# A change to a kernel

A Trainium2 kernel in Tile. Each change is traced through the code before it is run; then its result is given, and at the end why.

## The inputs

From the reference program:

~~~python
D_MODEL = 1024
BATCH = 1
SEQ = 2048
DEPTH = 1
N_MIXERS = 4
MIXER_WIDTH = D_MODEL // 4
D_MIX = N_MIXERS * MIXER_WIDTH
SGU_HEADS = 4
SGU_CHUNK = 128
S5_GROUP = 16
S5_GROUPS = MIXER_WIDTH // S5_GROUP
S5_STATE = 64
S5_DT_MIN = 1e-3
S5_DT_MAX = 1e-1
LRU_HEADS = 4
LRU_CONV = 4
LRU_C = 8.0
FOX_HEADS = 4
FOX_HEAD_DIM = MIXER_WIDTH // FOX_HEADS
ATTN_BLOCK = 128
D_FF = 4 * D_MODEL
RMS_EPS = 1e-6
D_IN_PROJ = 8 * MIXER_WIDTH + FOX_HEADS
kernel_name = "hybrid_parallel_heads_sgu_s5_rglru_fox"
_first_inputs = setup_inputs
_narrow_inputs = setup_inputs
~~~

The reference program's inputs, by name, type and shape:

~~~text
x: float32 [1, 2048, 1024]
norm1_g: float32 [1, 1024]
w_in: float32 [1, 1024, 2052]
sgu_norm_g: float32 [1, 256]
sgu_w: float32 [1, 4, 128, 128]
sgu_b: float32 [1, 4, 128]
s5_lambda_re: float32 [1, 16, 64]
s5_lambda_im: float32 [1, 16, 64]
s5_log_dt: float32 [1, 16]
s5_b_re: float32 [1, 16, 64, 16]
s5_b_im: float32 [1, 16, 64, 16]
s5_c_re: float32 [1, 16, 16, 64]
s5_c_im: float32 [1, 16, 16, 64]
s5_d: float32 [1, 256]
s5_glu_w: float32 [1, 256, 256]
s5_glu_b: float32 [1, 256]
lru_conv_w: float32 [1, 4, 256]
lru_conv_b: float32 [1, 256]
lru_wa: float32 [1, 4, 64, 64]
lru_ba: float32 [1, 4, 64]
lru_wx: float32 [1, 4, 64, 64]
lru_bx: float32 [1, 4, 64]
lru_lambda: float32 [1, 256]
fox_fgate_b: float32 [1, 4]
mix_norm_g: float32 [1, 1024]
w_out: float32 [1, 1024, 1024]
norm2_g: float32 [1, 1024]
w_mlp_in: float32 [1, 1024, 4096]
w_mlp_out: float32 [1, 4096, 1024]
final_g: float32 [1024]
~~~

## The kernel

This version passes the check below. Parts that the changes do not touch are left out, as marked.

~~~python
from contextlib import ExitStack
import concourse.bass as bass
import concourse.tile as tile
from concourse import mybir
F32 = mybir.dt.float32
F32R = mybir.dt.float32r
BF16 = mybir.dt.bfloat16
I32 = mybir.dt.int32
AF = mybir.ActivationFunctionType
ALU = mybir.AluOpType
AX = mybir.AxisListType
PSUM = bass.MemoryType.PSUM
DRAM = bass.MemoryType.DRAM
ADD, SUB, MUL, MAX = ALU.add, ALU.subtract, ALU.mult, ALU.max
EPS = 1e-6
SP, ACT, DVE, POOL = (getattr(mybir.EngineType, n) for n in ("SP", "Activation", "DVE", "Pool"))
def rsqrt_(nc, pool, out, ss, inv_n, nm, eng=None):
    shp = list(ss.shape)
    m = pool.tile(shp, F32, tag=nm + "m", name=nm + "m")
    y = pool.tile(shp, F32, tag=nm + "y", name=nm + "y")
    t = pool.tile(shp, F32, tag=nm + "t", name=nm + "t")
    v = nc.vector
# ... lines 23 to 36 left out
def behind(tc, eng):
    ins = next(i for i in reversed(tc.nc.cur_bb.bb.instructions) if i.engine == eng)
    return tc.issue_after(ins)
def transpose(nc, out, in_, ident):
    nc.tensor.transpose(out=out, in_=in_, identity=ident)
def split(nc, hi, lo, src, eng=None):
    nc.scalar.copy(out=hi, in_=src)
    if eng is not None:
        eng.tensor_tensor(out=lo, in0=src, in1=hi.bitcast(F32), op=SUB)
        return
    nc.vector.tensor_tensor(out=lo, in0=src, in1=hi.bitcast(F32), op=SUB)
def transpose_split(nc, ps, ident, h_tiles, g_col, hiT, loT, ncol=8):
    for k in range(ncol):
        pt = ps.tile([128, 512], F32, tag="tp", name="tp")
        for j, h in enumerate(h_tiles):
            transpose(nc, out=pt[:, j * 128:(j + 1) * 128], in_=h[:, k * 128:(k + 1) * 128], ident=ident)
        nc.scalar.activation(out=hiT[:, k, :], in_=pt, func=AF.Copy, scale=g_col[:, k:k + 1])
        nc.vector.scalar_tensor_tensor(out=loT[:, k, :], in0=pt, scalar=g_col[:, k:k + 1],
                                       in1=hiT[:, k, :].bitcast(F32), op0=MUL, op1=SUB)
        yield
class Small:
    def __init__(self, nc, pool, shape, nm):
        self.nc, self.pool, self.shape, self.nm, self.n = nc, pool, list(shape), nm, 0
    def t(self, dt=F32):
        self.n += 1
        nm = f"{self.nm}{self.n}"
        return self.pool.tile(self.shape, dt, tag=nm, name=nm)
    def tt(self, a, b, op, out=None):
        out = self.t() if out is None else out
        self.nc.vector.tensor_tensor(out=out, in0=a, in1=b, op=op)
        return out
    def ts(self, a, s1, op0, s2=None, op1=None, out=None):
        out = self.t() if out is None else out
        if op1 is None:
            self.nc.vector.tensor_scalar(out=out, in0=a, scalar1=s1, scalar2=None, op0=op0)
        else:
            self.nc.vector.tensor_scalar(out=out, in0=a, scalar1=s1, scalar2=s2, op0=op0, op1=op1)
        return out
    def stt(self, a, s, b, op0, op1, out=None):
        out = self.t() if out is None else out
        self.nc.vector.scalar_tensor_tensor(out=out, in0=a, scalar=s, in1=b, op0=op0, op1=op1)
        return out
    def exp(self, x):
        MAGIC = 12582912.0
# ... lines 81 to 106 left out
    def cos_sin(self, th):
        MAGIC = 12582912.0
# ... lines 109 to 113 left out
        PI = 3.1415925
# ... lines 115 to 123 left out
    def cmul(self, a, b):
        ar, ai = a
        br, bi = b
        re, im, t = self.t(), self.t(), self.t()
        self.tt(ar, br, MUL, out=re)
        self.tt(ai, bi, MUL, out=t)
        self.tt(re, t, SUB, out=re)
        self.tt(ar, bi, MUL, out=im)
        self.tt(ai, br, MUL, out=t)
        self.tt(im, t, ADD, out=im)
        return re, im
    def unit(self, a):
        q = self.tt(a[0], a[0], MUL)
        t = self.tt(a[1], a[1], MUL)
        self.tt(q, t, ADD, out=q)
        self.ts(q, -0.5, MUL, 1.5, ADD, out=q)
        return self.tt(a[0], q, MUL), self.tt(a[1], q, MUL)
def row_bcast(nc, pool, src, n, nm):
    t = pool.tile([128, n], F32, tag=nm, name=nm)
    nc.sync.dma_start(out=t, in_=src.partition_broadcast(128))
    return t
def col(nc, pool, src, n, nm):
    t = pool.tile([128, n], F32, tag=nm, name=nm)
    nc.sync.dma_start(out=t, in_=src.rearrange("(k p) -> p k", p=128), allow_slow_non_contiguous=True)
    return t
class Clock:
    def __init__(self):
        self.t, self.last, self.later, self.fill, self.rate, self.due = 0.0, 0.0, [], iter(()), 0.0, 0.0
    def after(self, dt, fn, *a):
        self.later.append((self.t + dt, fn, a))
    def set_fill(self, gen, rate):
        self.fill, self.rate, self.due = gen, rate, 0.0
    def add(self, dt):
        self.t += dt
        if self.t - self.last >= 1.2:
            self.tick()
# ... lines 160 to 172 left out
    def flush(self):
        while self.later:
            n = len(self.later)
            self.t += 1.3
            self.tick()
    def run_fill(self, until):
        for _ in self.fill:
            self.t += 1.28
            self.last = self.t
            self.tick()
            if until():
                return
    def drain(self):
        for _ in self.fill:
            pass
class Banks:
    def use(self, pool, tag):
        self.pool, self.tag = pool, tag
    def tile(self, shape, dt, tag, name):
        return self.pool.tile(shape, dt, tag=self.tag, name=name)
RSETUP, RSTAGE = 0.25, 1.3
NRAW = 3
G0 = (1, 1, 1, 1)
R0, R1 = 1.2, 1.3
LF = 6.5
IDLE = ("c0", "c1", "xc0", "xc1", "sq")
QA, QS = (SP,), ()
AFTER = (mybir.EngineType.DVE,)
LC1, LC2, LA2, LA3 = 6.0, 21.0, 6.0, 9.0
def z_phase(tc, cst, A, S, T, ck, right, s5ps, setup, rows, stage, forget):
    nc = tc.nc
    D = 1024
    NQ = T // 512
    NH = NQ // 2
    MMT = 1 / 2.4e3
    ident = cst["ident"]
    with ExitStack() as es:
        mine = ExitStack()
        P = lambda n, b, **k: es.enter_context(tc.tile_pool(name=n, bufs=b, reuse_waits="tile", **k))
        R = lambda n, b, **k: mine.enter_context(tc.tile_pool(name=n, bufs=b, reuse_waits="tile", side="right", **k))
# ... lines 213 to 222 left out
        xp = early.enter_context(tc.tile_pool(name="z_x", bufs=4, reuse_waits="tile", side="right"))
# ... lines 224 to 227 left out
        K = {}
        def consts_c():
            cw = one.tile([128, 4, 2], F32, tag="cw", name="cw")
# ... lines 231 to 239 left out
            s2 = one.tile([128, 2], F32, tag="s2", name="s2")
            sp = Small(nc, one, [128, 2], "lsp").softplus_neg(lam)
            nc.vector.tensor_scalar(out=s2, in0=sp, scalar1=-2.0, scalar2=None, op0=MUL)
            wg = one.tile([128, 2, 2, 128], F32, tag="wg", name="wg")
# ... lines 244 to 249 left out
        def consts_a():
            K["sg_g"] = row_bcast(nc, one, A["sgu_norm_g"][0], 256, "sgg")
            wsr = mp.tile([128, 4, 128], F32, tag="c1", name="wsr")
            nc.sync.dma_start(out=wsr, in_=A["sgu_w"][0].rearrange("h t s -> t h s"))
            bsT = one.tile([128, 4], F32, tag="bsT", name="bsT")
            nc.sync.dma_start(out=bsT, in_=A["sgu_b"][0].rearrange("h t -> t h"), allow_slow_non_contiguous=True)
            K["bsT"] = bsT
            ck.after(4.0, consts_a2, wsr)
        def consts_a2(wsr):
            wsT = one.tile([128, 4, 128], F32, tag="wsT", name="wsT")
            wps = ps_m.tile([128, 4, 128], F32, tag="m", name="wps")
            for h in range(4):
                transpose(nc, out=wps[:, h, :], in_=wsr[:, h, :], ident=ident)
            nc.vector.tensor_copy(out=wsT, in_=wps)
            nc.gpsimd.affine_select(out=wsT, in_=wsT, pattern=[[0, 4], [1, 128]], compare_op=ALU.is_ge, fill=0.0,
                                    base=0, channel_multiplier=-1)
            K["wsT"] = wsT
        win = A["w_in"][0]
        W = 256
        COLS = dict(cx=[(3 * W, 256)], gb=[(4 * W, 256), (2 * W, 256)], vf=[(7 * W, 260)], k=[(6 * W, 256)],
                    q=[(5 * W, 256)], uv=[(0, 512)])
        def quiet(fn, engines):
            with ExitStack() as e:
                for eng in engines:
                    e.enter_context(behind(tc, eng))
                return fn()
        def load(nm, shared=False, after=None):
            return quiet(lambda: load_(nm, shared), AFTER if after is None else after)
        def load_(nm, shared):
# ... lines 279 to 281 left out
            for i, k0 in enumerate(range(0, 8, kper)):
                wh = wp.tile([128, kper, n], F32R, tag="wh", name="wh")
                wl = wp.tile([128, kper, n], F32R, tag="wl", name="wl")
                if shared and i < len(IDLE):
                    raw = mp.tile([128, 512], F32, tag=IDLE[i], name="raw0")[:, 0:n].rearrange("p (k f) -> p k f", k=1)
                elif rp:
                    raw = rp[0].tile([128, kper, n], F32, tag="raw", name="raw")
                else:
                    if i % 2 == 0:
                        two = st.tile([128, 2, 512], F32, tag="gg", name="raws")
# ... lines 292 to 309 left out
        def prep(qi, groups=(4,)):
            hl = hp.tile([128, 2, 8, 512], F32R, tag="hl", name="hl")
            hTs[qi] = hl[:, 0], hl[:, 1]
            hi, lo = hTs[qi]
            ss = sm.tile([128, 4], F32, tag="ss", name="ss")
            rs = sm.tile([128, 4], F32, tag="rs", name="rs")
            for n, batch in enumerate(groups):
                j0 = sum(groups[:n])
                xs = {}
                for j in range(j0, j0 + batch):
                    xt = xp.tile([128, D], F32, tag="x", name="x")
                    nc.sync.dma_start(out=xt, in_=A["x"][0, qi * 512 + j * 128:qi * 512 + (j + 1) * 128, :])
                    jk = mp.tile([128, D], BF16, tag="jk", name="jk")
# ... lines 323 to 331 left out
                for j in range(j0, j0 + batch):
                    sl = slice(j * 128, (j + 1) * 128)
                    for k0 in (0, 4):
                        pt = ps_m.tile([128, 4, 128], F32, tag="m", name="tp")
# ... lines 336 to 340 left out
                    state["tiles"] = qi * 4 + j + 1
                    yield
        def mm_tok(hT, j, ws):
            n = ws[0][0].shape[-1]
            pz = ps_z.tile([128, n], F32, tag="z", name="z")
            hi, lo = hT
            sl = slice(j * 128, (j + 1) * 128)
            for k in range(8):
                wh, wl = ws[k]
                nc.tensor.matmul(pz, lhsT=hi[:, k, sl], rhs=wh, start=(k == 0), stop=False)
                nc.tensor.matmul(pz, lhsT=hi[:, k, sl], rhs=wl, start=False, stop=False)
                nc.tensor.matmul(pz, lhsT=lo[:, k, sl], rhs=wh, start=False, stop=(k == 7))
                ck.add(3 * n * MMT)
            return pz
        def mm_ch(hT, b, ws):
            pz = ps_z.tile([128, 512], F32, tag="z", name="z")
            hi, lo = hT
            sl = slice(b * 128, (b + 1) * 128)
            for k in range(8):
                wh, wl = ws[k]
                nc.tensor.matmul(pz, lhsT=wh[:, sl], rhs=hi[:, k, :], start=(k == 0), stop=False)
                nc.tensor.matmul(pz, lhsT=wh[:, sl], rhs=lo[:, k, :], start=False, stop=False)
                nc.tensor.matmul(pz, lhsT=wl[:, sl], rhs=hi[:, k, :], start=False, stop=(k == 7))
                ck.add(3 * 512 * MMT)
            return pz
        def conv(qi, b, pz):
            cx = mp.tile([128, 3 + 512], F32, tag="cx", name="cx")
# ... lines 368 to 372 left out
            tail = sm.tile([128, 3], F32, tag=f"ct{b}", name=f"ct{b}")
            nc.gpsimd.tensor_copy(out=tail, in_=cx[:, 512:515])
            state["cx", b] = tail
            xc = mp.tile([128, 512], F32, tag=f"xc{b}", name=f"xc{b}")
# ... lines 377 to 382 left out
        def mix_c1(qi, b, xc):
            gs = []
            for gi, bias in ((0, K["ba"]), (1, K["bx"])):
                pg = ps_m.tile([128, 512], F32, tag="m", name="pg")
                nc.tensor.matmul(pg, lhsT=K["wg"][:, gi, b, :], rhs=xc, start=True, stop=True)
                g = mp.tile([128, 512], F32, tag=f"c{gi}", name=f"c{gi}")
# ... lines 389 to 394 left out
            rc = mp.tile([128, 3 + 512], F32, tag="cx", name="rc")[:, 0:512]
            nc.gpsimd.tensor_scalar(out=rc, in0=r, scalar1=-1.0, scalar2=1.0, op0=MUL, op1=ADD)
            nc.vector.reciprocal(out=rc, in_=rc)
            sq = mp.tile([128, 512], F32, tag="sq", name="sq")
# ... lines 399 to 403 left out
            h = mp.tile([128, 512], F32, tag=f"xc{b}", name=f"h{b}")
            init = 0.0 if qi == 0 else state["h", b]
            nc.vector.tensor_tensor_scan(out=h, data0=a, data1=sq, initial=init, op0=MUL, op1=ADD)
            ht = sm.tile([128, 1], F32, tag=f"ht{b}", name=f"ht{b}")
# ... lines 408 to 410 left out
        def scale_rows(qi, c0, y, nm):
            ss = sm.tile([128, 4], F32, tag=nm + "ss", name=nm + "ss")
            rs = sm.tile([128, 4], F32, tag=nm + "rs", name=nm + "rs")
            for j in range(4):
                jk = mpa.tile([128, 256], BF16, tag="jka", name="jka")
                nc.scalar.activation(out=jk, in_=y[:, j, :], func=AF.Square, accum_out=ss[:, j:j + 1])
            rsqrt_(nc, sm, rs, ss, 1.0 / 256, nm, nc.gpsimd)
            for j in range(4):
                nc.gpsimd.tensor_scalar(out=y[:, j, :], in0=y[:, j, :], scalar1=rs[:, j:j + 1], scalar2=1.0,
                                        op0=MUL, op1=MUL)
            nc.gpsimd.dma_start(out=S["ys"][qi * 512:(qi + 1) * 512, c0:c0 + 256].rearrange("(j p) f -> p j f", p=128), in_=y)
        def mix_c2(qi, gg, j):
            hs = state["hs", qi]
            ph = ps_m.tile([128, 256], F32, tag="m", name="ph")
            for b in range(2):
                transpose(nc, out=ph[:, b * 128:(b + 1) * 128], in_=hs[b][:, j * 128:(j + 1) * 128], ident=ident)
            nc.vector.tensor_tensor(out=gg[:, j, :], in0=ph, in1=gg[:, j, :], op=MUL)
            if j == 3:
                scale_rows(qi, 512, gg, "nc")
        def mix_a2(qi, uvs, h):
            y = uvs[:, :, 0:256]
            pm = ps_m.tile([128, 4, 64], F32, tag="m", name="pm")
            nc.tensor.matmul(pm, lhsT=K["wsT"][:, h, :], rhs=uvs[:, :, 256 + h * 64:320 + h * 64], start=True, stop=True)
            nc.vector.scalar_tensor_tensor(out=y[:, :, h * 64:(h + 1) * 64], in0=pm, scalar=K["bsT"][:, h:h + 1],
                                           in1=uvs[:, :, h * 64:(h + 1) * 64], op0=ADD, op1=MUL)
            if h == 3:
                scale_rows(qi, 0, y, "ny")
        def use(qi, nm, ws):
            hT = hTs[qi]
            tsl = slice(qi * 512, (qi + 1) * 512)
            if nm == "cx":
                for b in range(2):
                    xc = conv(qi, b, mm_ch(hT, b, ws))
                    ck.after(LC1, mix_c1, qi, b, xc)
                gg = state["gg", qi]
                for j in range(4):
                    ck.after(LC2 + 1.3 * j, mix_c2, qi, gg, j)
            elif nm in ("q", "k"):
                qk = 0 if nm == "q" else 1
                sc = 0.125 if nm == "q" else 1.0
                for b in range(2):
                    pz = mm_ch(hT, b, ws)
                    hi = st.tile([128, 512], F32R, tag="qh", name="qh")
                    lo = st.tile([128, 512], F32R, tag="ql", name="ql")
                    nc.scalar.activation(out=hi, in_=pz, func=AF.Copy, scale=sc)
                    nc.vector.scalar_tensor_tensor(out=lo, in0=pz, scalar=sc, in1=hi.bitcast(F32), op0=MUL, op1=SUB)
                    for s, t, e in ((0, hi, nc.scalar), (1, lo, nc.gpsimd)):
                        e.dma_start(out=S["qk"][qk, 2 * b:2 * b + 2, s, :, tsl], in_=t.bitcast(F32))
            elif nm == "gb":
                gg = st.tile([128, 2, 512], F32, tag="gg", name="gg").rearrange("p j (k f) -> p (j k) f", f=256)
                state["gg", qi] = gg
                for j in range(4):
                    pz = mm_tok(hT, j, ws)
                    nc.scalar.activation(out=gg[:, j, :], in_=pz[:, 0:256], func=AF.Gelu_apprx_tanh)
                    zb = st.tile([128, 256], F32, tag="zb", name="zb")
                    nc.scalar.copy(out=zb, in_=pz[:, 256:512])
                    r0 = qi * 512 + j * 128
                    nc.scalar.dma_start(out=S["zb"][r0:r0 + 128, :], in_=zb)
            elif nm == "uv":
                uvs = mpa.tile([128, 4, 512], F32, tag="uvs", name="uvs")
                ss = sm.tile([128, 4], F32, tag="ass", name="ass")
                rs = sm.tile([128, 4], F32, tag="ars", name="ars")
                for j in range(4):
                    pz = mm_tok(hT, j, ws)
                    nc.scalar.activation(out=uvs[:, j, :], in_=pz, func=AF.Gelu_apprx_tanh)
                    jk = mpa.tile([128, 256], BF16, tag="jka", name="jka")
                    nc.scalar.activation(out=jk, in_=uvs[:, j, 256:], func=AF.Square, accum_out=ss[:, j:j + 1])
                rsqrt_(nc, sm, rs, ss, 1.0 / 256, "na")
                for j in range(4):
                    nc.vector.scalar_tensor_tensor(out=uvs[:, j, 256:], in0=uvs[:, j, 256:], scalar=rs[:, j:j + 1],
                                                   in1=K["sg_g"], op0=MUL, op1=MUL)
                for h in range(4):
                    ck.after((LA3 if qi == 3 else LA2) + 1.3 * h, mix_a2, qi, uvs, h)
            else:
                for j in range(4):
                    if qi == 0 and j:
                        while state["tiles"] <= j:
                            next(state["ahead"])
                    pz = mm_tok(hT, j, ws)
                    vt = st.tile([128, 4, 2, 64], F32R, tag="qh", name="vt")
                    pv = pz[:, 0:256].rearrange("p (h d) -> p h d", h=4)
                    nc.scalar.copy(out=vt[:, :, 0, :], in_=pv)
                    nc.vector.tensor_tensor(out=vt[:, :, 1, :], in0=pv, in1=vt[:, :, 0, :].bitcast(F32), op=SUB)
                    nc.scalar.copy(out=S["fl"][:, qi * 4 + j, :], in_=pz[:, 256:260])
                    r0 = qi * 512 + j * 128
                    nc.gpsimd.dma_start(out=S["v"][r0:r0 + 128], in_=vt.bitcast(F32))
        def open_stage():
            mine.close()
            rp.clear()
            pools = [right.enter_context(tc.tile_pool(name=n, bufs=b, reuse_waits="tile", side="right"))
                     for n, b in (("b_big", 1), ("b_wk", 2), ("b_w1", 1))]
            ck.set_fill(stage(pools, s5ps, state["zs"], lambda: st.tile([128, 2, 512], F32, tag="gg", name="raws")), RSTAGE)
        ws = {}
        first = prep(0, G0)
        next(first)
        ws["vf"] = load("vf", True, ())
        next(first)
        next(first)
        ck.set_fill(first, R0)
        state["ahead"] = first
        use(0, "vf", ws["vf"])
        ck.drain()
        ws["k"] = load("k")
        second = prep(1)
        ck.set_fill(second, R1)
        use(0, "k", ws["k"])
        ck.drain()
        quiet(consts_a, QA)
        use(1, "vf", ws["vf"])
        ws["uv"] = load("uv")
        tables = setup(sp5, s5ps)
        quiet(lambda: next(tables), QS)
        ck.set_fill(tables, RSETUP)
        use(1, "k", ws["k"])
        ws["q"] = load("q")
        consts_c()
        for qi in (0, 1):
            use(qi, "uv", ws["uv"])
            if qi == 1:
                ws["gb"] = load("gb")
            use(qi, "q", ws["q"])
        ws["cx"] = load("cx")
        for qi in range(4):
            if qi in (1, 2):
                nxt = prep(qi + 1)
                ck.set_fill(nxt, 0.6)
            use(qi, "gb", ws["gb"])
            if qi == 3:
                early.close()
                state["zs"] = rows(right.enter_context(tc.tile_pool(name="b_z", bufs=1, reuse_waits="tile")))
                ws["vf"] = load("vf")
            use(qi, "cx", ws["cx"])
            if qi in (1, 2):
                ck.drain()
            ck.set_fill(tables, RSETUP)
        ck.drain()
        ck.after(LC2 + 5.0, open_stage)
        ws["k"] = load("k")
        use(2, "vf", ws["vf"])
        use(3, "vf", ws["vf"])
        ws["uv"] = load("uv")
        ck.after(LF, forget)
        use(2, "k", ws["k"])
        use(2, "uv", ws["uv"])
        use(3, "k", ws["k"])
        ws["q"] = load("q")
        use(3, "uv", ws["uv"])
        use(2, "q", ws["q"])
        use(3, "q", ws["q"])
        ck.flush()
J = 8
NPR = 8
def s5_scratch(dp):
    return dict(G=dp.tile([NPR, 128, 2, 128], F32, name="s5G"), CA=dp.tile([NPR, 128, 2, 2, 128], F32, name="s5CA"),
                W=dp.tile([NPR, 2, 128, 128], F32, name="s5W"), TB=dp.tile([NPR, 128, 2, 256], F32, name="s5TB"))
def s5_setup(tc, cst, A, D5, r8_all, pool, ps):
# ... lines 567 to 569 left out
    NP = 4
    T = lambda shape, nm, dt=F32: pool.tile(shape, dt, tag=nm, name=nm)
# ... lines 572 to 580 left out
    for half in range(NPR // NP):
        p0 = half * NP
        prs = slice(p0, p0 + NP)
        pre = T([128, NP], "lre")
# ... lines 585 to 649 left out
        for t, raw in ((CAr, craw[0]), (CAi, craw[1])):
            pc = ps.tile([128, 64], F32, tag="m", name="pc")
# ... lines 652 to 666 left out
        for r in range(NP):
            gs = T([128, 2, 128], "gs")
            for ri, t in enumerate((ABr, ABi)):
                pg = ps.tile([128, 128], F32, tag="m", name="pgt")
# ... lines 671 to 674 left out
            for two in range(2):
                sl = slice(two * 64, (two + 1) * 64)
                pk = ps.tile([16, 128], F32, tag="m", name="pk")
# ... lines 678 to 701 left out
        for a in range(8):
# ... lines 703 to 706 left out
            if a < 7:
                if a == 0:
                    nxt, E = ob, e
                else:
                    E = m.unit(m.cmul(E, e))
# ... lines 712 to 714 left out
def s5_rows(tc, pool, zb, T):
    zs = []
    for cb in range(T // J // 128):
        z = pool.tile([128, J, 256], F32, tag=f"zs{cb}", name=f"zs{cb}")
        tc.nc.sync.dma_start(out=z, in_=zb[cb * 1024:(cb + 1) * 1024, :].rearrange("(c j) f -> c j f", j=J))
        zs.append(z)
    return zs
def s5_stage(tc, cst, A, D5, r8_all, zs, ys, pools, ps, T=2048):
# ... lines 723 to 726 left out
    NC = T // J
    CB = NC // 128
    glw = big.tile([128, 2, 256], F32, tag="glw", name="glw")
    nc.sync.dma_start(out=glw, in_=A["s5_glu_w"][0].rearrange("(k p) f -> p k f", p=128))
    glb = big.tile([128, 256], F32, tag="glb", name="glb")
    nc.sync.dma_start(out=glb, in_=A["s5_glu_b"][0].partition_broadcast(128))
    yb = zs
    def part_0(pr):
        Gt = wk.tile([128, 2, 128], F32, tag="G", name="G")
        nc.sync.dma_start(out=Gt, in_=D5["G"][pr])
        Wt = wk.tile([128, 2, 128], F32, tag="W", name="W")
        for two in range(2):
            nc.sync.dma_start(out=Wt[:, two], in_=D5["W"][pr, two])
        Ct = wk.tile([128, 2, 2, 128], F32, tag="C", name="C")
        nc.sync.dma_start(out=Ct, in_=D5["CA"][pr])
        Tt = wk.tile([128, 2, 256], F32, tag="T", name="T")
        nc.sync.dma_start(out=Tt, in_=D5["TB"][pr])
        zgs = []
        for cb in range(CB):
            zg = wk.tile([128, 2, J, 16], F32, tag="zg", name="zg")
# ... lines 747 to 749 left out
    def part_u(zgs):
        us = []
        for two in range(2):
            pu = ps.tile([128, NC], F32, tag="m", name="pu")
            for cb in range(CB):
                transpose(nc, out=pu[:, cb * 128:(cb + 1) * 128], in_=zgs[cb][:, two].rearrange("c j h -> c (j h)"),
                                    ident=ident)
            u = wk.tile([128, NC], F32, tag=f"u{two}", name=f"u{two}")
            nc.scalar.copy(out=u, in_=pu)
            us.append(u)
        return us
    def part_a(pr, Gt, Wt, Ct, Tt, us):
        cos, sin = Tt[:, 0, :NC], Tt[:, 1, :NC]
        pS = ps.tile([128, 2, NC], F32, tag="m", name="pS")
# ... lines 764 to 767 left out
        t = [w1.tile([128, NC], F32, tag=f"r{i}", name=f"r{i}") for i in range(4)]
# ... lines 769 to 775 left out
        q = [w1.tile([128, NC], F32, tag=f"q{i}", name=f"q{i}") for i in range(2)]
        for i in range(2):
            v.tensor_tensor_scan(out=q[i], data0=r8, data1=t[2 * i], initial=0.0, op0=MUL, op1=ADD)
        Sr = w1.tile([128, NC + 1], F32, tag="Sr", name="Sr", bufs=2)
        Si = w1.tile([128, NC + 1], F32, tag="Si", name="Si", bufs=2)
# ... lines 781 to 789 left out
    def part_b(pr, us, Sr, Si, Wt, Ct):
        for cb in range(CB):
            py = ps.tile([128, 2, J, 16], F32, tag="m", name="py")
            csl = slice(cb * 128, (cb + 1) * 128)
            o = py.rearrange("c w j h -> c w (j h)")
            for ri, Sx in enumerate((Sr, Si)):
                nc.tensor.matmul(o, lhsT=Sx[:, csl], rhs=Ct[:, ri], start=(ri == 0), stop=False)
            for two in range(2):
                nc.tensor.matmul(o[:, two, :], lhsT=us[two][:, csl], rhs=Wt[:, two, :], start=False, stop=(two == 1))
            dst = yb[cb][:, :, pr * 32:(pr + 1) * 32].rearrange("c j (two h) -> c two j h", two=2)
            nc.scalar.copy(out=dst, in_=py)
# ... lines 801 to 827 left out
    ss = big.tile([128, CB * J], F32, tag="bss", name="bss")
    rs = big.tile([128, CB * J], F32, tag="brs", name="brs")
    def glu_a(cb, j):
        pt = ps.tile([128, 2, 128], F32, tag="m", name="pt")
        for b in range(2):
            transpose(nc, out=pt[:, b, :], in_=yb[cb][:, j, b * 128:(b + 1) * 128], ident=ident)
        yT = wk.tile([128, 2, 128], F32, tag="W", name="yT")
        nc.scalar.copy(out=yT, in_=pt)
        return yT
    def glu_b(j, yT, gt):
        pg = ps.tile([128, 256], F32, tag="m", name="pgl")
        for b in range(2):
            nc.tensor.matmul(pg, lhsT=yT[:, b, :], rhs=glw[:, b, :], start=(b == 0), stop=(b == 1))
        v.tensor_tensor(out=gt[:, j, :], in0=pg, in1=glb, op=ADD)
    JG = 4
    yTs = glu_a(0, 0)
    for n in range(CB * J // JG):
        cb, j0 = n * JG // J, n * JG % J
        gt = big.tile([128, JG, 256], F32, tag="gt", name="gt", bufs=2)
# ... lines 847 to 865 left out
NEG = -1.0e30
PB = 20
ORDER = (2, 3, 1, 0)
class Att:
    def __init__(self, tc, cst, S, es, ck, T=2048, H=4):
        self.tc, self.nc, self.cst, self.S, self.ck, self.T, self.H = tc, tc.nc, cst, S, ck, T, H
        self.PB, self.stored, self.left = PB, set(), len(ORDER)
        self.idle = False
        P = lambda n, b, **k: es.enter_context(tc.tile_pool(name=n, bufs=b, reuse_waits="tile", **k))
        self.hd = P("a_hd", 3)
        self.vp = P("a_v", 3)
        self.pp = P("a_p", self.PB)
        self.pt = P("a_pt", 3)
        self.op = P("a_o", 1)
        self.sm = P("a_sm", 12)
        self.cm = P("a_cm", 4)
        self.ps_s = P("a_pss", 2, space=PSUM)
        self.ps_t = P("a_pst", 3, space=PSUM)
        self.ps_o = P("a_pso", 2, space=PSUM)
    def load(self, G, h, eng=None):
        nc, S = self.nc, self.S
        eng = eng or nc.sync
        qt, ks, ngc = [], [], []
        for s in range(2):
            q = self.hd.tile([128, 512], F32R, tag=f"q{s}", name=f"q{s}", bufs=2)
            src = S["qk"][0, h, s, :, G * 512:(G + 1) * 512].rearrange("(o p) t -> o p t", o=1)
            eng.dma_start(out=q.bitcast(F32), in_=src.to_broadcast([2, 64, 512]))
            qt.append(q)
        for c in range(0, G + 1, 2):
            w = min(2, G + 1 - c) * 512
            sl = slice(c * 512, c * 512 + w)
            k = self.hd.tile([128, 1024], F32R, tag="ks", name="ks")
            eng.dma_start(out=k[:, :w].bitcast(F32), in_=S["qk"][1, h, :, :, sl].rearrange("s p t -> (s p) t"))
            n = self.hd.tile([128, 1024], F32, tag="ngc", name="ngc")
            eng.dma_start(out=n[:, :w], in_=S["negc"][h, sl].partition_broadcast(128))
            for i in range(0, w, 512):
                ks.append(k[:, i:i + 512])
                ngc.append(n[:, i:i + 512])
        return qt, ks, ngc
    def load_v(self, G, h):
        vs = []
        for c in range(0, G + 1, 2):
            m = min(2, G + 1 - c)
            v = self.vp.tile([128, 8, 2, 64], F32R, tag="vs", name="vs")
            self.nc.sync.dma_start(out=v[:, :4 * m].bitcast(F32), in_=self.S["v"][c * 512:(c + m) * 512, h]
                                   .rearrange("(t p) s d -> p t s d", p=128))
            vs += [v[:, 4 * i:4 * i + 4] for i in range(m)]
        return vs
    def scores(self, units, us):
# ... lines 915 to 917 left out
        for n, (G, h) in enumerate(units):
            qt, ks, ngc = nxt
            u = us[n]
            ls = self.sm.tile([128, 4, 4], F32, tag="ls", name="ls", bufs=8)
            u["ls"], u["P"] = ls, {}
            for j in range(4):
                mx = self.sm.tile([128, 6], F32, tag="mx", name="mx")
                nm = 0
                cq = self.cm.tile([128, 128], F32, tag="ck", name="ck")
                nc.gpsimd.affine_select(out=cq, in_=ngc[G][:, j * 128:(j + 1) * 128], pattern=[[-1, 128]],
                                        compare_op=ALU.is_ge, fill=NEG, base=0, channel_multiplier=1)
                for c in range(G + 1):
                    w = 512 if c < G else (j + 1) * 128
                    p = self.pp.tile([128, 512], F32, tag="p", name="p")
                    u["P"][j, c] = p
                    s_ = self.ps_s.tile([128, 512], F32, tag="s", name="s")
# ... lines 934 to 943 left out
                    if c == G:
                        ng = self.sm.tile([128, 1], F32, tag="ng", name="ng")
# ... lines 946 to 957 left out
    def turn(self, u, G, kk):
        nc = self.nc
        j0 = max(0, kk - 4 * G)
        t = self.ps_t.tile([128, 512], F32, tag="t", name="t")
# ... lines 962 to 966 left out
        hi = self.pt.tile([128, 512], F32R, tag="ph", name="ph")
        lo = self.pt.tile([128, 512], F32R, tag="pl", name="pl")
# ... lines 969 to 971 left out
    def value(self, n, u, G, h, kk, parts, yo):
# ... lines 973 to 975 left out
        if kk == 0:
            u["o"] = self.ps_o.tile([128, 512], F32, tag="o", name="o")
# ... lines 978 to 982 left out
        if kk == nk - 1:
            ob = self.op.tile([128, 512], F32, tag="ob", name="ob", bufs=2)
            nc.scalar.copy(out=ob, in_=o)
            rl = self.sm.tile([128, 4, 1], F32, tag="rl", name="rl", bufs=3)
            lt = self.sm.tile([128, 4, 1], F32, tag="lt", name="lt", bufs=3)
# ... lines 988 to 990 left out
    def unite(self, G, h, ob, rl, yo):
        nc = self.nc
        y = self.ps_t.tile([128, 4, 64], F32, tag="t", name="yt")
        for j in range(4):
            nc.tensor.matmul(y[:, j, :], lhsT=ob[:, j * 128:(j + 1) * 128], rhs=self.cst["ii"], start=True, stop=True)
        nc.vector.tensor_tensor(out=yo[:, :, h, :], in0=y, in1=rl.to_broadcast([128, 4, 64]), op=MUL)
        if h == self.H - 1:
            self.store(G, yo)
    def store(self, G, yo):
        nc, sm = self.nc, self.sm
        ss = sm.tile([128, 4], F32, tag="ss", name="ss", bufs=2)
        rs = sm.tile([128, 4], F32, tag="rs", name="rs", bufs=2)
        for j in range(4):
            jk = self.op.tile([128, self.H * 64], BF16, tag="jk", name="jk")
# ... lines 1005 to 1012 left out
    def done(self, G):
        self.stored.add(G)
    def run(self, rates):
        self.rates = rates
        H, LAG = self.H, 2
# ... lines 1018 to 1023 left out
        vs = self.load_v(*units[0])
        for n, (G, h) in enumerate(units):
            u = us[n]
            self.ck.rate = self.rates[0] if n == 0 else self.rates[1]
            while "done" not in u:
                next(sc)
# ... lines 1030 to 1033 left out
            if h == 0:
                yo = self.op.tile([128, 4, H, 64], F32, tag="yo", name="yo", bufs=2)
# ... lines 1036 to 1047 left out
def forget_gates(tc, cst, A, S, pool, ps, ck, done, T=2048):
    nc = tc.nc
    NT = T // 128
    bf = pool.tile([128, 4], F32, tag="bf", name="bf")
# ... lines 1052 to 1056 left out
    tot = pool.tile([128, 4, NT + 1], F32, tag="tot", name="tot")
    off = pool.tile([128, 4, NT + 1], F32, tag="off", name="off")
    c = pool.tile([128, 4, NT], F32, tag="cc", name="cc")
    cT = pool.tile([4 * NT, 128], F32, tag="cT", name="cT")
    def sums():
        pt = ps.tile([128, NT, 4], F32, tag="m", name="ptot")
        nc.tensor.matmul(pt.rearrange("p t h -> p (t h)"), lhsT=cst["ones"], rhs=nff, start=True, stop=True)
        nc.vector.memset(tot[:, :, 0], 0.0)
        nc.vector.tensor_copy(out=tot[:, :, 1:], in_=pt.rearrange("p t h -> p h t"))
        for h in range(4):
            nc.vector.tensor_tensor_scan(out=off[:, h, :], data0=cst["ones"][:, 0:NT + 1], data1=tot[:, h, :], initial=0.0, op0=MUL, op1=ADD)
        pc = ps.tile([128, NT, 4], F32, tag="m", name="pcum")
        nc.tensor.matmul(pc.rearrange("p t h -> p (t h)"), lhsT=cst["upper"], rhs=nff, start=True, stop=True)
        nc.vector.tensor_tensor(out=c, in0=pc.rearrange("p t h -> p h t"), in1=off[:, :, 0:NT], op=ADD)
    def rows():
        pT = ps.tile([4 * NT, 128], F32, tag="m", name="pcT")
        transpose(nc, out=pT, in_=c.rearrange("p h t -> p (h t)"), ident=cst["ident"])
        nc.vector.tensor_copy(out=cT, in_=pT)
        nc.sync.dma_start(out=S["negc"].rearrange("h (t p) -> (h t) p", p=128), in_=cT)
        done()
# ... lines 1077 to 1079 left out
def wout_weights(tc, cst, A, ks, wp, raws, ws):
    nc = tc.nc
    def parts(k, raw):
        g = cst["gm"][:, k:k + 1]
        wh, wl = ws[k]
        nc.scalar.activation(out=wh, in_=raw, func=AF.Copy, scale=g)
        nc.vector.scalar_tensor_tensor(out=wl, in0=raw, scalar=g, in1=wh.bitcast(F32), op0=MUL, op1=SUB)
    todo = []
    for k in ks:
# ... lines 1089 to 1092 left out
        wh = wp.tile([128, 1024], F32R, tag=f"h{k}", name=f"h{k}")
        wl = wp.tile([128, 1024], F32R, tag=f"l{k}", name=f"l{k}")
        raws.append(raws.pop(0))
        raw = raws[-1]()
        nc.sync.dma_start(out=raw, in_=A["w_out"][0, k * 128:(k + 1) * 128, :])
        ws[k] = (wh, wl)
        todo.append((k, raw))
    while todo:
# ... lines 1101 to 1103 left out
def wout_jobs(tc, cst, ws, S, x, tiles, pools, ps_t, ps_o, ready, late):
    nc = tc.nc
    yp, tp, xp = pools
    ys, got, jobs, todo, half = {}, {}, [], list(tiles), []
    def row(a, t):
        return a[t * 128:(t + 1) * 128, :]
    def choose():
        for t in half:
            if ready(t):
                half.remove(t)
                jobs.append((t, range(6, 8), S["x1"][t]))
                return True
        if todo:
            t = todo.pop(0)
            if ready(t):
                jobs.append((t, range(8), row(x, t)))
            else:
                half.append(t)
                jobs.append((t, range(6), row(x, t)))
            return True
        return False
    def fetch(n):
        tt, ks, _ = jobs[n]
        y = yp.tile([128, 1024], F32, tag="y", name="y")
        nc.sync.dma_start(out=y[:, :len(ks) * 128], in_=S["ys"][tt * 128:(tt + 1) * 128, ks[0] * 128:(ks[-1] + 1) * 128])
        ys[n] = y
    def turn(n, i):
        m = min(4, len(jobs[n][1]) - i)
        hi = tp.tile([128, 4, 128], F32R, tag="hi", name="hi")
        lo = tp.tile([128, 4, 128], F32R, tag="lo", name="lo")
        pt = ps_t[0].tile([128, 4, 128], F32, tag="t", name="tp")
        for k in range(m):
            transpose(nc, out=pt[:, k, :], in_=ys[n][:, (i + k) * 128:(i + k + 1) * 128], ident=cst["ident"])
        split(nc, hi[:, :m, :], lo[:, :m, :], pt[:, :m, :])
        for k in range(m):
            got[n, i + k] = hi[:, k, :], lo[:, k, :]
    def start(n):
        while n >= len(jobs):
            if choose():
                fetch(n)
                for _ in range(4):
                    yield
            elif half:
                yield
            else:
                return
        for i in range(0, len(jobs[n][1]), 4):
            if (n, i) not in got:
                turn(n, i)
                yield
    yield from start(0)
    n = 0
    while n < len(jobs):
        tt, ks, src = jobs[n]
        xp.append(xp.pop(0))
        xt = xp[-1].tile([128, 1024], F32, tag="x", name="x")
# ... lines 1160 to 1165 left out
        for f in range(2):
            nsl = slice(f * 512, (f + 1) * 512)
            po = ps_o()
            for i, k in enumerate(ks):
                if f == 1 and i % 4 == 0 and m in ys and (m, i) not in got and i < len(jobs[m][1]):
                    turn(m, i)
                hi, lo = got[n, i]
                wh, wl = ws[k]
                nc.tensor.matmul(po, lhsT=hi, rhs=wh[:, nsl], start=(i == 0), stop=False)
                nc.tensor.matmul(po, lhsT=hi, rhs=wl[:, nsl], start=False, stop=False)
                nc.tensor.matmul(po, lhsT=lo, rhs=wh[:, nsl], start=False, stop=(i == len(ks) - 1))
                if i == len(ks) - 1:
# ... lines 1178 to 1183 left out
RAW = 2
def shifted(pool, n, at, tag):
    return pool.tile([128, n + 128], F32R, tag=tag, name=tag)[:, at:at + n]
class MLP:
    def __init__(self, tc, cst, final_g, x1, w1, w2, out, T=2048):
        self.tc, self.nc, self.cst, self.x1, self.w1, self.w2, self.out, self.T = tc, tc.nc, cst, x1, w1, w2, out, T
        self.final_g = final_g
        self.D, self.FF = w1.shape
        self.KD = self.D // 128
        self.HT = 1024
        self.NQ, self.NTT = self.HT // 512, self.HT // 128
        self.es = ExitStack()
        self.P = lambda n, b, **k: self.es.enter_context(tc.tile_pool(name=n, bufs=b, reuse_waits="tile", **k))
        P = self.P
        self.big = P("m_big", self.NQ)
        self.hp = P("m_h", 4)
        self.sm = P("m_sm", 2)
        self.jkp = P("m_jk", 1)
        self.w1p = P("m_w1", 2)
        self.ps_t = P("m_pst", 2, space=PSUM)
        self.w1t = {}
        self.halves = list(reversed(range(T // self.HT)))
        for i in range(2):
            self.load1(self.halves[0], i)
        self.hT = {}
    def load1(self, half, i):
        nc, KD = self.nc, self.KD
        if half == self.halves[0]:
            wh = self.w1p.tile([128, KD, 128], F32R, tag="w1h", name="w1h")
        else:
            wh = shifted(self.w1q, KD * 128, 4 * (i % 32), "w1g").rearrange("p (k f) -> p k f", k=KD)
        wl = self.w1p.tile([128, KD, 128], F32R, tag="w1l", name="w1l")
        raw = self.w1p.tile([128, KD, 128], F32, tag="raw", name="raw", bufs=RAW)
        nc.sync.dma_start(out=raw, in_=self.w1[:, i * 128:(i + 1) * 128].rearrange("(k p) f -> p k f", p=128))
        split(nc, wh, wl, raw)
        self.w1t[half, i] = wh, wl
    def prep(self, half):
        nc, D = self.nc, self.D
        for q in range(self.NQ):
            ss = self.sm.tile([128, 4], F32, tag="ss", name="ss")
            rs = self.sm.tile([128, 4], F32, tag="rs", name="rs")
            xs = []
            for j in range(4):
                r0 = half * self.HT + q * 512 + j * 128
                xt = self.hp.tile([128, D], F32, tag="h", name="h")
                nc.sync.dma_start(out=xt, in_=self.x1[r0 // 128])
                jk = self.jkp.tile([128, D], BF16, tag="jk", name="jk")
# ... lines 1231 to 1238 left out
            hi = self.big.tile([128, self.KD, 512], F32R, tag="hi", name="hi")
            lo = self.big.tile([128, self.KD, 512], F32R, tag="lo", name="lo")
            self.hT[half, q] = (hi, lo)
            yield from transpose_split(nc, self.ps_t, self.cst["ident"], xs, self.cst["g2"], hi, lo, self.KD)
    def run(self):
        nc, P, D, KD, HT, NQ, NTT = self.nc, self.P, self.D, self.KD, self.HT, self.NQ, self.NTT
        w1, w2, hT = self.w1, self.w2, self.hT
        sm, jkp = self.sm, self.jkp
        hidp = P("m_hid", 3)
        tmp = P("m_tmp", 2)
        w2p = P("m_w2", 2)
        accp = P("m_acc", NTT)
        gp = P("m_gf", 1)
        self.w1q = P("m_w1q", 2)
        ps_i = P("m_psi", 3, space=PSUM)
        ps_o = P("m_pso", 3, space=PSUM)
        NS = self.FF // 256
        gf = gp.tile([128, D], F32, tag="gf", name="gf")
        nc.sync.dma_start(out=gf, in_=self.final_g.partition_broadcast(128))
        acc = {}
        def mlp_in(half, s):
            ws, hid = [], []
            for sub in range(2):
                if (half, 2 * s + sub) not in self.w1t:
                    self.load1(half, 2 * s + sub)
                ws.append(self.w1t.pop((half, 2 * s + sub)))
                hh = hidp.tile([128, HT], F32R, tag="hh", name="hh")
                hl = hidp.tile([128, HT], F32R, tag="hl", name="hl")
                hid.append((hh, hl))
            order = [(sub, q) for sub in range(2) for q in range(NQ)]
            if s == NS - 1:
                order = [(sub, q) for q in range(NQ) for sub in range(2)]
            for sub, q in order:
                pt = ps_i.tile([128, 512], F32, tag="pi", name="pi")
                (hi, lo), (wh, wl), (hh, hl) = hT[half, q], ws[sub], hid[sub]
                for k in range(KD):
                    nc.tensor.matmul(pt, lhsT=wh[:, k, :], rhs=hi[:, k, :], start=(k == 0), stop=False)
                    nc.tensor.matmul(pt, lhsT=wh[:, k, :], rhs=lo[:, k, :], start=False, stop=False)
                    nc.tensor.matmul(pt, lhsT=wl[:, k, :], rhs=hi[:, k, :], start=False, stop=(k == KD - 1))
                r = tmp.tile([128, 512], F32, tag="r", name="r")
                sl = slice(q * 512, (q + 1) * 512)
# ... lines 1280 to 1284 left out
        def mlp_out(half, s, hid):
            last = s == NS - 1
            ws = []
            for sub in range(2):
                f0 = s * 256 + sub * 128
                wh = shifted(w2p, D, 4 * ((2 * s + sub) % 32), "w2h")
                wl = shifted(w2p, D, 4 * ((2 * s + sub) % 32), "w2l")
                raw = w2p.tile([128, D], F32, tag="raw", name="raw", bufs=RAW)
                nc.sync.dma_start(out=raw, in_=w2[f0:f0 + 128, :])
                split(nc, wh, wl, raw)
                ws.append((wh, wl))
            for tt in range(NTT):
                tsl = slice(tt * 128, (tt + 1) * 128)
                r0 = half * HT + tt * 128
                if s == 0:
                    acc[tt] = accp.tile([128, D], F32, tag="acc", name="acc")
                    nc.sync.dma_start(out=acc[tt], in_=self.x1[r0 // 128])
                for n in range(D // 512):
                    nsl = slice(n * 512, (n + 1) * 512)
                    po = ps_o.tile([128, 512], F32, tag="po", name="po")
                    for sub in range(2):
                        (hh, hl), (wh, wl) = hid[sub], ws[sub]
                        nc.tensor.matmul(po, lhsT=hh[:, tsl], rhs=wh[:, nsl], start=(sub == 0), stop=False)
                        nc.tensor.matmul(po, lhsT=hh[:, tsl], rhs=wl[:, nsl], start=False, stop=False)
                        nc.tensor.matmul(po, lhsT=hl[:, tsl], rhs=wh[:, nsl], start=False, stop=(sub == 1))
                    nc.vector.tensor_tensor(out=acc[tt][:, nsl], in0=po, in1=acc[tt][:, nsl], op=ADD)
                if last:
                    ss = sm.tile([128, 1], F32, tag="fss", name="fss")
                    rs = sm.tile([128, 1], F32, tag="frs", name="frs")
                    jk = jkp.tile([128, D], BF16, tag="jk", name="jk")
# ... lines 1315 to 1318 left out
                    nc.sync.dma_start(out=self.out[r0:r0 + 128, :], in_=acc[tt])
        steps = [(half, s) for half in self.halves for s in range(NS)]
        prev = None
        for half, s in steps:
            hid = mlp_in(half, s)
            if s == NS - 1 and half != self.halves[-1]:
                for _ in self.prep(self.halves[self.halves.index(half) + 1]):
                    pass
            if prev is not None:
                mlp_out(*prev)
            prev = (half, s, hid)
        mlp_out(*prev)
        self.es.close()
RATES = 2.3, 0.5
NX, NO, XB = 2, 3, 2
def hybrid_kernel(tc, A, out, T=2048):
    nc = tc.nc
    with ExitStack() as top:
        cp = top.enter_context(tc.tile_pool(name="const", bufs=1))
        dp = top.enter_context(tc.tile_pool(name="scratch", bufs=1, space=DRAM))
        ident = cp.tile([128, 128], F32, name="ident")
# ... lines 1340 to 1343 left out
        S = dict(fl=cp.tile([128, T // 128, 4], F32, name="fl"),
                 zb=dp.tile([T, 256], F32, name="zb"), qk=dp.tile([2, 4, 2, 64, T], F32, name="qk"),
                 v=dp.tile([T, 4, 2, 64], F32, name="v"), ys=dp.tile([T, 1024], F32, name="ys"),
                 negc=dp.tile([4, T], F32, name="negc"), x1=[dp.tile([128, 1024], F32, name=f"x1_{t}") for t in range(T // 128)])
        D5 = s5_scratch(dp)
        r8 = cp.tile([128, NPR], F32, name="r8")
        pool = lambda es, n, b, **k: es.enter_context(tc.tile_pool(name=n, bufs=b, reuse_waits="tile", **k))
        def consts(a1):
            ones = a1.tile([128, 128], F32, name="ones")
            nc.gpsimd.memset(ones, 1.0)
            upper = a1.tile([128, 128], F32, name="upper")
            nc.gpsimd.affine_select(out=upper, in_=ones, pattern=[[1, 128]], compare_op=ALU.is_ge, fill=0.0, base=0,
                                    channel_multiplier=-1)
            cst.update(ones=ones, upper=upper)
            ii = cp.tile([128, 64], F32, name="ii")
            nc.gpsimd.tensor_tensor(out=ii, in0=ident[:, 0:64], in1=ident[:, 64:128], op=ADD)
            cst["ii"] = ii
        ck = Clock()
        with tc.manual_schedule(engines={mybir.EngineType.PE}):
            side = ExitStack()
            p5 = Banks()
            def forget():
                es = ExitStack()
                a1 = pool(es, "f_one", 1, side="right")
                consts(a1)
                forget_gates(tc, cst, A, S, a1, p5, ck, es.close, T)
# ... lines 1370 to 1373 left out
            def bank():
                b = ps_o[0]
                if st["at"].idle and len(b) == 1:
                    b.append((st["at"].ps_s, "s"))
                b.append(b.pop(0))
                p, t = b[-1]
                return p.tile([128, 512], F32, tag=t, name="po")
            def beside(p, ps, zs, gg):
# ... lines 1382 to 1388 left out
                yield from wout_weights(tc, cst, A, range(6), w6, [lambda: wo[0].tile([128, 1024], F32, tag="y", name="raw"),
                                                                   lambda: gg().rearrange("p a f -> p (a f)")], ws)
                while "at" not in st:
                    yield
                wp = pool(eo, "o_w2", 1, side="right")
# ... lines 1394 to 1396 left out
                late = [wout_weights(tc, cst, A, (k,), wp, [lambda: wo[2][0].tile([128, 1024], F32, tag="x", name="raw")], ws) for k in (6, 7)]
                yield from wout_jobs(tc, cst, ws, S, x, tiles, wo, ps_t, bank,
                                          lambda t: t // 4 in st["at"].stored, late)
            z_phase(tc, cst, A, S, T, ck, side, p5,
                        lambda p, ps: s5_setup(tc, cst, A, D5, r8, p, ps),
                        lambda p: s5_rows(tc, p, S["zb"], T), beside, forget)
            st["at"] = at = Att(tc, cst, S, ea, ck, T)
            p5.use(at.ps_t, "t")
            ps_t[0] = at.ps_t
            at.run(RATES)
            ew.close()
            ea.close()
            M = MLP(tc, cst, A["final_g"], S["x1"], A["w_mlp_in"][0], A["w_mlp_out"][0], out, T)
            ps_t[0] = pool(eo, "o_pst", 2, space=PSUM, side="right")
            at.idle = False
            ps_o[0] = [(pool(eo, "o_pso2", NO, space=PSUM, side="right"), "po")]
            if NX:
                wo_x[0].append(pool(eo, "o_x3", NX, side="right"))
            p0 = M.prep(M.halves[0])
            n = [0]
            def more():
                n[0] += 1
                if n[0] > 4:
                    next(p0, None)
# ... lines 1421 to 1425 left out
_INS = ["x", "norm1_g", "w_in", "sgu_norm_g", "sgu_w", "sgu_b",
# ... lines 1427 to 1429 left out
def kernel(**inputs):
# ... lines 1431 to 1435 left out
    for name in _INS:
        a = _np.ascontiguousarray(inputs[name])
        arrays[f"in_{name}_dram"] = a
        aps[name] = nc.dram_tensor(f"in_{name}_dram", a.shape, mybir.dt.from_np(a.dtype), kind="ExternalInput").ap()
    out = nc.dram_tensor("out_0_dram", (1, 2048, 1024), F32, kind="ExternalOutput").ap()
# ... lines 1441 to 1445 left out
~~~

## The check

Each version is built for the chip and then run in the instruction-level simulator with its race detector on. The run must end, and the outputs must be finite and agree with the reference within bounds. A version can fail by a data race, a semaphore race, a deadlock, NaN or inf, wrong values, a read of memory that it has not written, or a refusal by the build. The simulator fills memory that was never written with NaN and refuses most reads of bytes that still belong to an earlier tile. Tile gives a tile its slot at its first write; tiles of one tag take their slots in the order in which the code first writes them, while other ready work may be reordered; a deadlock over slots is found when the kernel is built.

## Change 1, to the kernel above

~~~diff
--- before.py
+++ after.py
@@ -548,15 +548,15 @@
         ws["k"] = load("k")
         use(2, "vf", ws["vf"])
         use(3, "vf", ws["vf"])
-        ws["uv"] = load("uv")
+        ws["q"] = load("q")
         ck.after(LF, forget)
         use(2, "k", ws["k"])
+        use(2, "q", ws["q"])
+        use(3, "k", ws["k"])
+        ws["uv"] = load("uv")
         use(2, "uv", ws["uv"])
-        use(3, "k", ws["k"])
-        ws["q"] = load("q")
+        use(3, "q", ws["q"])
         use(3, "uv", ws["uv"])
-        use(2, "q", ws["q"])
-        use(3, "q", ws["q"])
         ck.flush()
 J = 8
 NPR = 8
@@ -1182,8 +1182,6 @@
         n = m
         yield from start(n)
 RAW = 2
-def shifted(pool, n, at, tag):
-    return pool.tile([128, n + 128], F32R, tag=tag, name=tag)[:, at:at + n]
 class MLP:
     def __init__(self, tc, cst, final_g, x1, w1, w2, out, T=2048):
         self.tc, self.nc, self.cst, self.x1, self.w1, self.w2, self.out, self.T = tc, tc.nc, cst, x1, w1, w2, out, T
@@ -1208,10 +1206,7 @@
         self.hT = {}
     def load1(self, half, i):
         nc, KD = self.nc, self.KD
-        if half == self.halves[0]:
-            wh = self.w1p.tile([128, KD, 128], F32R, tag="w1h", name="w1h")
-        else:
-            wh = shifted(self.w1q, KD * 128, 4 * (i % 32), "w1g").rearrange("p (k f) -> p k f", k=KD)
+        wh = self.w1p.tile([128, KD, 128], F32R, tag="w1h", name="w1h")
         wl = self.w1p.tile([128, KD, 128], F32R, tag="w1l", name="w1l")
         raw = self.w1p.tile([128, KD, 128], F32, tag="raw", name="raw", bufs=RAW)
         nc.sync.dma_start(out=raw, in_=self.w1[:, i * 128:(i + 1) * 128].rearrange("(k p) f -> p k f", p=128))
@@ -1249,7 +1244,6 @@
         w2p = P("m_w2", 2)
         accp = P("m_acc", NTT)
         gp = P("m_gf", 1)
-        self.w1q = P("m_w1q", 2)
         ps_i = P("m_psi", 3, space=PSUM)
         ps_o = P("m_pso", 3, space=PSUM)
         NS = self.FF // 256
@@ -1287,8 +1281,8 @@
             ws = []
             for sub in range(2):
                 f0 = s * 256 + sub * 128
-                wh = shifted(w2p, D, 4 * ((2 * s + sub) % 32), "w2h")
-                wl = shifted(w2p, D, 4 * ((2 * s + sub) % 32), "w2l")
+                wh = w2p.tile([128, D], F32R, tag="w2h", name="w2h")
+                wl = w2p.tile([128, D], F32R, tag="w2l", name="w2l")
                 raw = w2p.tile([128, D], F32, tag="raw", name="raw", bufs=RAW)
                 nc.sync.dma_start(out=raw, in_=w2[f0:f0 + 128, :])
                 split(nc, wh, wl, raw)
~~~

### Trace

1. The hunks, in order.
   - End of `z_phase`: `load("q")` and `load("uv")` swap places. The uses become k2, q2, k3, uv2, q3, uv3. Tags touched include `wh`, `wl`, `gg`, `uvs`, `qh`, `ql`, `z`, `m`.
   - `shifted` is deleted.
   - `load1`: `wh` is always `w1p` tag `w1h`, [128, KD, 128].
   - `run`: pool `m_w1q` is deleted.
   - `mlp_out`: `w2h` and `w2l` become plain [128, D] tiles.

2. Is every weight set loaded before its use, and not overwritten early? `load("k")` precedes vf2 and vf3; `load("q")` precedes k2 and q2; `load("uv")` precedes uv2. When q is loaded, k is live and vf has had its last use. When uv is loaded, k has had its last use (k3) and q is live. Before the change, uv was loaded beside k, and q beside uv. Two sets are live at most, k+q and then q+uv, and the second pair is the same as the older uv+q pair. The depth of `wp` and the value of `kper` are left out, but no new combination exceeds what was already held.

3. Which raw buffer does the uv load now take? `open_stage` is due 26 after the cx work. Per quarter, vf costs 4·8·3·260/2400 = 10.4, so two cost 20.8. k2 adds 10.24, so `open_stage` fires inside k2, and `forget` (20.8 + 6.5 = 27.3) fires after it, both as before. The uv load then sits near 20.8 + 3·10.24 = 51.5, after `rp.clear()`. It takes the branch `two = st.tile([128, 2, 512], F32, tag="gg", name="raws")`. A 512-column slice fits one half of that tile. The last gg reader, `mix_c2`, was queued for 21 + 3.9 = 24.9, so it was issued earlier. The slicing lines are left out; the printed shape holds n = 512, and no fault shows.

4. Can the stage's own use of `gg` form a circle with that load? `beside` passes a lambda that takes `gg` tiles for `wout_weights`. Their readers are `parts`, on ScalarE and VectorE, which depend on a DMA and on weight slots in another pool, not on the uv matmuls. The old q load used the same branch at about 61.8, so the new load meets less stage progress. Part of both functions is left out; the printed lines give no cycle.

5. Does `uvs` survive until its readers? `mix_a2` for uv2 is queued at 6.0, 7.3, 8.6 and 9.9 after uv2. The block between uv2 and uv3 is now q3, 16 adds of 3·512/2400 = 0.64, total 10.24. Formerly it was k3, with the same count. uv3's first write of `uvs` comes after a further 5.12 of `mm_tok`. All four reader calls are therefore written ahead of it, even with one slot.

6. uv3 is now last, so its `mix_a2` calls at 9.0 to 12.9 have no matmul behind them. `ck.flush()` loops `while self.later`, adding 1.3 and ticking, inside the pool scope. The calls are emitted before `z_phase` closes its pools. Extra ticks may advance the stage; it yields at `while "at" not in st`, so it cannot pass that point.

7. Do the DRAM consumers still follow their producers? `S["qk"]` is written by k and q uses, all before `Att` is built. `S["ys"]` columns 0:256 are written from `scale_rows(qi, 0, y, "ny")`, issued at the latest in the flush; `wout_jobs` needs `at` before it fetches. `S["fl"]` is complete after vf3, before `forget`. Tile derives the waits.

8. MLP, `w1h` with two slots. Step 0 takes the two tiles from `__init__`. Step 1 writes new ones, which wait for step 0's matmuls; those precede in PE order and do not need the new tiles. At the half switch, step 16 writes `w1h` after step 15's pair, the same rotation. `w1t` keys carry `half`, so no stale tile is popped.

9. `w2h` and `w2l`: `split` writes all D columns of hi and lo, and `wh[:, nsl]` reads 0:512 and 512:1024. Every byte read is written. `hi.bitcast(F32)` on an F32R tile is already used for `w1h`. The old spare 128 columns were never read. No printed reference to `shifted` or `w1q` remains.

10. Space falls: two `w1g` slots of 4608 bytes go, and each of four w2 slots shrinks by 512 bytes. Base addresses remain element-aligned tile starts.

11. Weighing: the riskiest new access is the uv load through `gg` after `rp.clear()`; the [128, 2, 512] shape and the earlier issue of `mix_c2` close it as far as printed. A slot cycle in unprinted lines is the remaining doubt. The forecast is a pass.

Verdict before the run: it passes the check (chance of passing: 85 in 100).

### Result

The version passed the check. It also gave the right result on a Trainium2 chip.

## Why change 1 passed

A near version deadlocked:

~~~text
DeadlockException: Deadlock detected!
Tile uvs_5807 (needed by I-5835, InstActivation from kernel.py::475) is waiting for a slot of tag 'uvs' (without tag= or offset=, a tile's tag is its name) of pool 'z_mixa' (bufs=1); all of that tag's slots are held by uvs_5391.
Tile ks_6100 (needed by I-6101, InstDMACopy from kernel.py::898) is waiting for a slot of tag 'ks' (without tag= or offset=, a tile's tag is its name) of pool 'a_hd' (bufs=3); all of that tag's slots are held by ks_6073, ks_6077, ks_6096.
[cut]
~~~

From that version to this one:

~~~diff
--- before.py
+++ after.py
@@ -552,9 +552,9 @@
         ck.after(LF, forget)
         use(2, "k", ws["k"])
+        use(2, "q", ws["q"])
         use(3, "k", ws["k"])
         ws["uv"] = load("uv")
-        use(2, "q", ws["q"])
+        use(2, "uv", ws["uv"])
         use(3, "q", ws["q"])
-        use(2, "uv", ws["uv"])
         use(3, "uv", ws["uv"])
         ck.flush()
~~~

The place most easily broken is the single `uvs` buffer. Its slot from uv2 stays held until the four `mix_a2` calls, which `ck.after` defers by 6.0, 7.3, 8.6 and 9.9. Tiles of one tag are first written in the order of the code, and uv3 and `scale_rows`, which the last `mix_a2` call runs, both take `jka` tiles from `mpa`, the pool of `uvs`. So those calls must be written before uv3's first activation.

`use(3, "q", ws["q"])` between the two uv uses keeps this right. It adds 16 · 0.64 = 10.24, and uv3's first `mm_tok` adds 8 · 0.64 = 5.12. That makes 15.36 before the first write of the new tile, past 9.9.

The near version placed `use(2, "uv", ...)` directly before `use(3, "uv", ...)`. Only 5.12 had passed, less than the earliest 6.0. Its message says `uvs_5807` waits in `z_mixa` (bufs=1) for the slot that `uvs_5391` holds. The printed code then closes a circle. uv3's first `jka` tile, whose activation reads the new `uvs` tile, is written at 5.12, before the `jka` tiles of uv2's `scale_rows`, due at 9.9. Those tiles must wait for it, while the new `uvs` tile waits for `scale_rows` to finish with the old one. TensorE, kept in written order, may also have stalled on `z` slots, but that pool's depth is left out. The `ks` line is likely a consequence.

The rule comes from the message and the code: a one-slot tile's readers must be written before the next tile's first write where the fixed order of a tag or of an engine would otherwise put them behind that write.

The trace in hindsight. The forecast was right. Step 5 decided it: it named the 6.0 to 9.9 delays, q3's 10.24 and the further 5.12, and held "even with one slot"; the message now confirms bufs=1. The recounts agree: 20.8, 27.3, 51.5, 61.8, and 4608 bytes per `w1g` slot. Steps 2, 3 and 4 leaned on left-out parts of `load_`, `beside` and the stage, and step 5 on the left-out `tick`. The pass settles the doubt over a slot cycle at build in those places for this order. The run on the chip gave the right result too.

To carry over. When uses of a one-slot tile with deferred readers are reordered, add up the clock between one use and the next first write, and check that every deferred reader is written before that write.
